# A change to a kernel

A Trainium2 kernel in raw Bass. Each change is traced through the code before it is run; then its result is given, and at the end why.

## The inputs

From the reference program:

~~~python
D_MODEL = 2048
BATCH = 1
SEQ = 128
DEPTH = 1
DEC_BATCH = 1
DEC_SEQ = 512
PAST_LEN = 128
GRID_W = 64
HEAD_DIM = 128
N_DIFF_HEADS = 8
DIFF_QK_DIM = HEAD_DIM // 2
N_GQA_HEADS = 8
N_GQA_KV_HEADS = 2
GQA_GROUP = N_GQA_HEADS // N_GQA_KV_HEADS
MIX_WIDTH = (N_DIFF_HEADS + N_GQA_HEADS) * HEAD_DIM
DIFF_QK_W = N_DIFF_HEADS * 2 * DIFF_QK_DIM
DIFF_V_W = N_DIFF_HEADS * HEAD_DIM
GQA_Q_W = N_GQA_HEADS * HEAD_DIM
GQA_KV_W = N_GQA_KV_HEADS * HEAD_DIM
IN_PROJ_W = 2 * DIFF_QK_W + DIFF_V_W + GQA_Q_W + 2 * GQA_KV_W
N_EXPERTS = 16
CAPACITY_FACTOR = 2
D_EXPERT = D_MODEL // 2
Q_BLOCK = 128
ROPE_THETA = 10000.0
NORM_EPS = 1e-6
N_MOD = 6
kernel_name = "hybrid_diff_gqa_ec_diffusion_step"
~~~

The reference program's inputs, by name, type and shape:

~~~text
x_prompt: float32 [1, 128, 2048]
x_sample: float32 [1, 512, 2048]
c: float32 [1, 2048]
cache_diff_k: float32 [1, 1, 128, 8, 2, 64]
cache_diff_v: float32 [1, 1, 128, 8, 128]
cache_gqa_k: float32 [1, 1, 128, 2, 128]
cache_gqa_v: float32 [1, 1, 128, 2, 128]
c_ctx: float32 [2048]
norm1_g: float32 [1, 2048]
norm2_g: float32 [1, 2048]
w_mod: float32 [1, 2048, 12288]
b_mod: float32 [1, 12288]
w_in: float32 [1, 2048, 4608]
w_out: float32 [1, 2048, 2048]
diff_lambda_q1: float32 [1, 64]
diff_lambda_k1: float32 [1, 64]
diff_lambda_q2: float32 [1, 64]
diff_lambda_k2: float32 [1, 64]
diff_subln_g: float32 [1, 128]
gqa_q_norm_g: float32 [1, 128]
gqa_k_norm_g: float32 [1, 128]
w_router: float32 [1, 2048, 16]
w_expert_gate: float32 [1, 16, 2048, 1024]
w_expert_up: float32 [1, 16, 2048, 1024]
w_expert_down: float32 [1, 16, 1024, 2048]
final_norm_g: float32 [2048]
~~~

## The kernel

This version passes the check below. Parts that the changes do not touch are left out, as marked.

~~~python
import math
from contextlib import ExitStack
import numpy as np
import concourse.bass as bass
from concourse import mybir
from concourse.alu_op_type import AluOpType as ALU
F32 = mybir.dt.float32
F32R = mybir.dt.float32r
BF16 = mybir.dt.bfloat16
U32 = mybir.dt.uint32
ACT = mybir.ActivationFunctionType
AX = mybir.AxisListType.X
P = 128
D = 2048
KC = D // P
LAT, CTX = 512, 128
TOK = LAT + CTX
NT = TOK // P
TL = LAT // P
PAST = 128
NB = 512
HD = 128
DH, GH, KVH = 8, 8, 2
HEADS = DH + GH
# ... lines 25 to 27 left out
NE = 16
DE = 1024
CL, CX = 2 * LAT // NE, 2 * CTX // NE
CAP = CL + CX
# ... lines 32 to 34 left out
DQ = HD // 2
SLOT = 2048
HALF = 1024
RING_A, RING_B, RING_M, RING_O = 4, 2, 2, 4
PLACES = 8
HI_B = 3
HI_D = 3
# ... lines 42 to 44 left out
ROW_PAD = 16
# ... lines 46 to 84 left out
    at, after = {}, []
# ... lines 86 to 186 left out
def build(nc, a, rope, outs):
# ... lines 188 to 191 left out
    with ctx:
        def sb(name, shape, dt=F32):
            return ctx.enter_context(nc.sbuf_tensor(name, shape, dt))
        def sem(name):
            return ctx.enter_context(nc.semaphore(name))
        acc_d = nc.dram_tensor("acc_d", [TOK, D], F32, kind="Internal").ap()
        x1_d = nc.dram_tensor("x1_d", [TOK, D], F32, kind="Internal").ap()
        rstd_d = nc.dram_tensor("rstd_d", [TOK, ROW_PAD], F32, kind="Internal").ap()
# ... lines 200 to 202 left out
        H0 = 0
        L0 = H0 + KC * TOK
        Q0 = L0 + KC * TOK
        K0 = Q0 + HEADS * TOK
        R0 = K0 + (DH + KVH) * (TOK + PAST)
        W0 = R0 + RING_B * SLOT
# ... lines 209 to 221 left out
        OUT_AT = [R0, R0 + SLOT, K0 + HI_D * HALF, K0 + HI_D * HALF + SLOT]
        E_LAST = W0 + 7040
        E_AT = [E_LAST, R0, L0, R0 + SLOT, L0 + SLOT, K0 + HI_D * HALF, L0 + 2 * SLOT, K0 + HI_D * HALF + SLOT,
                L0 + 3 * SLOT, L0 + 4 * SLOT, K0, Q0 + 4 * SLOT]
        assert len(E_AT) == RING_E and E_LAST + SLOT == END and K0 + SLOT <= OUT_AT[2] and OUT_AT[3] + SLOT <= R0
        parts_B = rounded_views("B", [("x_hi", H0, KC, TOK), ("x_lo", L0, KC, TOK), ("w_lo", R0, RING_B, SLOT),
                                      ("w_hi", W0, HI_B, HALF)])
        parts_D = rounded_views("D", [("oT_hi", H0, HEADS, TOK), ("oT_lo", L0, HEADS, TOK), ("w_hi", K0, HI_D, HALF),
                                      ("w_lo2", OUT_AT[2], 1, SLOT), ("w_lo3", OUT_AT[3], 1, SLOT),
                                      ("w_lo0", OUT_AT[0], 1, SLOT), ("w_lo1", OUT_AT[1], 1, SLOT)])
        arena = sb("arena", [P, END])
        def at(off, *dims):
            v = arena[:, off:off + int(np.prod(dims))]
            if len(dims) == 2:
                v = v.rearrange("p (a b) -> p a b", a=dims[0])
            elif len(dims) == 3:
                v = v.rearrange("p (a b c) -> p a b c", a=dims[0], b=dims[1])
            elif len(dims) == 4:
                v = v.rearrange("p (a b c d) -> p a b c d", a=dims[0], b=dims[1], c=dims[2])
            return v
        xrows = at(Q0, NT, D)
        xT = at(L0, KC, TOK)
        junkA = at(W0, D)
        vrows = at(H0 + RING_A * SLOT, P)[0:32, :]
        brows = at(H0 + RING_A * SLOT + 128, P)[0:96, :]
        lamv = at(K0 + (DH + KVH - 1) * (TOK + PAST), 2, 2, DQ)
        prows = at(H0 + RING_A * SLOT + 256, 2 * P)[0:24, :]
        cdk_rows = at(H0 + RING_A * SLOT + 512, DH * HD)
        cgk_rows = at(H0 + RING_A * SLOT + 1536, KVH * HD)
        grows = at(H0 + RING_A * SLOT + 1792, P)[0:33, :]
        macs = at(Q0, 2, D)
        assert 2 * D <= DH * TOK
        qT = at(Q0, HEADS, TOK)
        kT = at(K0, DH + KVH, TOK + PAST)
        V = at(H0, NT + 1, VW)
        assert (NT + 1) * VW == 12 * TOK
        ropeK = at(M0 + RING_M * SLOT, TL, 2, HD)
# ... lines 259 to 265 left out
        E = at(W0, 2, 2, TOK)
        PT = at(W0 + 2560, 2, TOK)
        orows = [at(W0 + 3840, HEADS, HD), at(H0 + 12 * TOK, HEADS, HD),
                 at(W0 + 6912, HEADS, HD)]
        assert 12 * TOK + HEADS * HD <= KC * TOK and W0 + 6912 + HEADS * HD <= END
        osq = at(W0 + 5888, DH * HD)
        oT = at(L0, HEADS, TOK)
        x1 = at(Q0, NT, D)
        G1 = at(W0, 2, D)
        gtmp = at(W0 + 4096, NB)
        LATE_BUF = [E_LAST, E_LAST + NB, K0 + HI_D * HALF + 2 * SLOT]
        assert LATE_BUF[2] + NB <= R0
        late_acc = at(E_LAST + 2 * NB, 2, NB)
        g2rows = at(LATE_BUF[2], P)[0:2 * KC]
        junkD = at(W0 + 4608, NB // 2).bitcast(BF16)
        wr = at(W0 + 4864, KC, NE)
        wrm = at(W0 + 5120, 2, KC, NE)
        logit = at(W0 + 5632, NT, NE)
        aff = at(W0 + 5712, NT, NE)
        x1T = at(W0 + 5792, 2, 4 * P)
        assert W0 + 5792 + 8 * P <= E_LAST
        oT_hi, oT_lo = [parts_D["oT_hi"][i] for i in HI_AT], parts_D["oT_lo"]
        xs = at(H0, D + ROW_PAD)
        xsP = at(W0 + 4096, D)
# ... lines 290 to 299 stand in the diff
        G2 = at(W0 + 2048, D)
        fgB = at(W0, D)
        junkF = at(R0, D)
        finals = [x1[:, t, :] for t in range(TL)] + [at(E_AT[0], D)]
        ident = sb("ident", [P, P])
        vecT = sb("vecT", [P, 65])
        sublnT = sb("sublnT", [P, 1])
        bmodT = sb("bmodT", [P, 96])
# ... lines 308 to 331 left out
        rstdP = sb("rstdP", [P, NT, ROW_PAD])
        cst2 = sb("cst2", [2, 2 * NE])
        ones = at(W0 + 6816, P)[0:2]
        cstB = sb("cstB", [P, 2, NE])
        lmax = sb("lmax", [P, NT])
        affT = at(W0, TOK)[0:NE, :]
        vals = at(W0 + TOK, CAP)[0:NE, :]
        idx = at(W0 + TOK + CAP, CAP)[0:NE, :].bitcast(U32)
        idxf = at(W0 + TOK + 2 * CAP, CAP)[0:NE, :]
        g2T = sb("g2T", [P, 2, KC])
        gateC = sb("gateC", [CAP, NE])
        idxC = sb("idxC", [CAP, NE + 1], U32)
        gcol = sb("gcol", [CAP, 1])
        ssf = sb("ssf", [P, NT])
        ssr, rrow = ms2[0:CAP, 0:2], ms2[0:CAP, 2:3]
        rf = sb("rf", [P, NT])
        ps = ctx.enter_context(nc.psum_tensor("ps", [P, 8 * 512], F32))
        def bank(i, n=1):
            return ps[:, 512 * i:512 * (i + n)]
        c_in = sem("c_in")
        mod_landed = [sem(f"mod_landed{i}") for i in range(PLACES + RING_M)]
        w_landed = [sem(f"w_landed{i}") for i in range(RING_B)]
        out_landed = [sem(f"out_landed{i}") for i in range(RING_O)]
        mod_used = sem("mod_used")
        mod_done = sem("mod_done")
        mac_done = [sem(f"mac_done{v}") for v in range(2)]
        pick_ready = sem("pick_ready")
# ... lines 359 to 367 stand in the diff
        w_hi_ready = sem("w_hi_ready")
        w_lo_ready = sem("w_lo_ready")
        x_hi_ready = sem("x_hi_ready")
        x_lo_ready = sem("x_lo_ready")
        out_used = sem("out_used")
        xlanded = [sem(f"xlanded{i}") for i in range(RING_E)]
# ... lines 374 to 428 left out
        x1_squared = sem("x1_squared")
        rt_done = sem("rt_done")
# ... lines 431 to 449 left out
        gathered = sem("gathered")
        xs_scaled = sem("xs_scaled")
        t1_done = sem("t1_done")
# ... lines 453 to 481 left out
        def by_pairs(v):
            return v.rearrange("q (i p r) -> q i r p", p=P, r=2)
# ... lines 484 to 536 left out
        def unit(u):
# ... lines 538 to 540 left out
            scale = (DQ if j < DH else HD) ** -0.5
# ... lines 542 to 575 left out
        def _(sp):
# ... lines 577 to 604 left out
            def chunk_e(e, j):
                s = slot_e(j)
                if j < 16:
                    src = (wg_v, wu_v)[j % 2][bass.ds(e, 1), j // 2].rearrange("e p m -> (e p) m")
                    sp.dma_start(at(s, D), src).then_inc(xlanded[j % RING_E], 16)
                else:
                    src = wd_v[bass.ds(e, 1), j - 16].rearrange("e p n -> (e p) n")
                    sp.dma_start(at(s, D), src).then_inc(xlanded[j % RING_E], 16)
# ... lines 613 to 620 left out
            for cols, src in ((slice(DH * HD, VW), gv_d), (slice(0, NB), dv_d)):
                sp.dma_start(V[:, 0:TL, cols], src[0:LAT, :].rearrange("(t p) c -> p t c", p=P)).then_inc(v_in, 16)
                sp.dma_start(V[:, NT, cols], src[LAT:TOK, :]).then_inc(v_in, 16)
# ... lines 624 to 631 left out
            for t in range(NT):
                sp.dma_start(x1[:, t, :], x_dram(t)).then_inc(x_in[t], 16)
# ... lines 634 to 645 left out
            sp.wait_ge(rt_done, 4 * NT)
            sp.wait_ge(x1_squared, 4 * NT)
# ... lines 648 to 672 left out
        def _(pe):
# ... lines 674 to 678 left out
            for step in STEPS:
# ... lines 680 to 705 left out
                elif kind == "cols":
                    pe.wait_ge(mod_copied, step[1] + 1)
                    b = xp_bank(transposes_before(step))
                    for g in range(4):
                        cols = mstage[:, P * g:P * (g + 1)] if step[1] < 4 else by_pairs(mstage)[:, g // 2, g % 2, :]
# ... lines 711 to 778 left out
            def four_scored(u):
                _, _, comps, _, _, _ = unit(u)
                qs, ks = slice(P * TL, P * NT), slice(LAT + PAST, LAT + PAST + CTX)
                for i, j in enumerate(four_heads(u)):
                    for c in range(comps):
                        rows = slice(0, HD) if comps == 1 else slice(DQ * c, DQ * (c + 1))
# ... lines 785 to 787 left out
            def scores(u):
# ... lines 789 to 801 left out
                for n, (c, lo, hi) in enumerate(parts):
                    if n == 3:
                        pe.wait_ge(tail_scored, TAILS[u])
                    rows = slice(0, HD) if comps == 1 else slice(DQ * c, DQ * (c + 1))
# ... lines 806 to 877 left out
            def raw_transposes(n, t):
# ... lines 879 to 882 left out
                rows = by_pairs(x1[:, t, NB * n:NB * (n + 1)])
                for c in range(4):
                    mm = pe.transpose(bank(5 + i % 2)[:, P * c:P * (c + 1)], rows[:, c // 2, c % 2, :], ident[:, :])
                mm.then_inc(rt_done, 1)
# ... lines 887 to 896 left out
            for i in range(32):
# ... lines 898 to 921 left out
                if i in LATE_SUM_AT:
                    q = LATE_SUM_AT[i]
                    for v in range(2):
                        pe.wait_ge(late_done[v], KC * (q + 1))
                    for v in range(2):
                        for c in range(4):
                            col = 256 + KC * v + 4 * q + c
                            mm = pe.matmul(bank(7)[:, col:col + 1], late_acc[:, v, P * c:P * (c + 1)], pick[:, 0, 0:1],
# ... lines 930 to 936 stand in the diff
                    pe.wait_ge(wr_in, 16)
                    for k in range(KC):
                        mm = pe.matmul(bank(5)[0:2, 0:NE], modT[:, 3, :, k], wr[:, k, :], start=(k == 0), stop=(k == KC - 1))
                    mm.then_inc(cst_done, 1)
                if i == 6:
                    pe.wait_ge(cst_taken, 1)
                    pe.matmul(bank(6)[:, 0:2 * NE], ones[:, :], cst2[:, :], start=True, stop=True).then_inc(cst_done, 1)
                if n > 0 and 1 <= h <= NT:
                    if n == 1 and h == 1:
                        pe.wait_ge(router_w, 2)
                        pe.wait_ge(cst_taken, 2)
                    raw_transposes(n - 1, h - 1)
# ... lines 949 to 955 stand in the diff
                router(*turn.pop(0))
            while turn:
                router(*turn.pop(0))
            pe.wait_ge(out_taken, 4 * NT)
            pe.wait_ge(route_ready, 2)
# ... lines 961 to 964 left out
            pe.transpose(bank(3)[0:CAP, 0:NE], vals[:, :], ident[0:NE, 0:NE])
            pe.transpose(bank(3)[0:CAP, NE:2 * NE], idxf[:, :], ident[0:NE, 0:NE])
            pe.transpose(bank(3)[0:CX, 2 * NE:3 * NE], idxf[:, CL:CAP], ident[0:NE, 0:NE]).then_inc(route_turned, 1)
            pe.wait_ge(cols_ready, 1)
            def gathered_transposes(first):
                for k in range(KC):
                    if first and k % 6 == 0:
                        pe.wait_ge(xs_scaled, k // 6 + 1)
                    mm = pe.transpose(bank((3, 7, 4)[k // 6])[:, CAP * (k % 6):CAP * (k % 6 + 1)],
                                      xsP[0:CAP, P * k:P * (k + 1)], ident[0:CAP, 0:CAP])
                    if first and k in (5, 11):
                        mm.then_inc(t1_done, 1)
                mm.then_inc(t1_done, 1)
            def landed(e, j):
                pe.wait_ge(xlanded[j % RING_E], e * (16 * (XCH // RING_E)) + 16 * (j // RING_E + 1))
            def latent_round(b, rows, w_pair, start, stop):
                for q in range(4):
                    mm = pe.matmul(bank(b)[32 * q:32 * q + 32, :], rows[:, 32 * (q % 2):32 * (q % 2) + 32], w_pair[q // 2],
                                   start=start, stop=stop, skip_group_check=True)
                return mm
            def context_round(b, rows, w_four, start, stop):
                for q in range(4):
                    mm = pe.matmul(bank(b)[32 * q:32 * q + 32, :], rows, w_four[q], start=start, stop=stop,
# ... lines 988 to 1012 left out
            with pe.Fori(0, NE) as e:
                for i in range(6):
# ... lines 1015 to 1019 left out
                    if i == 3:
                        pe.wait_ge(xs_scaled, e + 4)
# ... lines 1022 to 1061 left out
        def _(act):
            was_taken(act, 0)
            act.activation(ctmp[:, :], vecT[:, 0:32], ACT.Exp, scale=-1.0).then_inc(silu_exp, 1)
# ... lines 1065 to 1067 left out
            def block_out(b):
# ... lines 1069 to 1072 left out
                for t in range(NT):
                    act.wait_ge(proj_done, NT * o + t + 1)
                    if b == 5:
                        act.activation(V[:, t if t < TL else NT, NB:2 * NB], bank(t), ACT.Copy).then_inc(proj_taken, 1)
                        continue
                    if former:
                        act.wait_ge(xp_done, transposes_before(("rows", former[-1], t)) + 1)
# ... lines 1080 to 1083 left out
                    act.activation(prow[:, t, :], bank(t), ACT.Copy).then_inc(proj_taken, 1)
# ... lines 1085 to 1090 left out
            for step in STEPS:
# ... lines 1092 to 1107 left out
                elif kind == "modcopy":
                    mi = step[1]
                    act.wait_ge(mod_done, mi + 1)
                    if mi > 0 and GROUPS[mi - 1] != 2:
                        act.wait_ge(xp_done, transposes_before(("cols", mi - 1)) + 1)
                    elif mi > 0:
                        act.wait_ge(mod_stored, 64)
                    act.activation(mstage, bank(5), ACT.Copy).then_inc(mod_copied, 1)
                elif kind == "split":
# ... lines 1117 to 1121 left out
                    act.activation(w_hi, raw, ACT.Copy).then_inc(w_hi_ready, 1)
                elif kind == "xsplit":
# ... lines 1124 to 1126 left out
                    for dst in (parts_B["x_hi"][k], xT[:, k, :]):
                        for v, cols in ((0, slice(0, LAT)), (1, slice(LAT, TOK))):
                            ins = act.activation(dst[:, cols], xT[:, k, cols], ACT.Identity, bias=modT[:, 0, v, k:k + 1],
                                                 scale=A1[:, v, k:k + 1])
# ... lines 1131 to 1133 left out
                elif kind == "rows":
# ... lines 1135 to 1137 left out
                    if blk in (0, 1):
                        dst = qT[:, 4 * blk:4 * blk + 4, P * t:P * (t + 1)]
                    elif blk in (6, 7):
                        dst = qT[:, DH + 4 * (blk - 6):DH + 4 * (blk - 5), P * t:P * (t + 1)]
                    else:
                        col = P * t if t < TL else LAT + PAST
                        dst = kT[:, 4 * (blk - 2):4 * (blk - 1), col:col + P] if blk < 4 else kT[:, DH:DH + KVH, col:col + P]
# ... lines 1145 to 1147 left out
                elif kind == "cache":
# ... lines 1149 to 1151 left out
                    act.activation(kT[:, h0:h0 + n, LAT:LAT + PAST], b[:, 0:n * HD].rearrange("p (h t) -> p h t", h=n),
                                   ACT.Copy).then_inc(xp_taken[i % 2], 1)
            def exps(u):
                t, j, comps, keys, _, scale = unit(u)
# ... lines 1156 to 1158 left out
                if is_four(u):
                    act.activation(four_probs(u), four_probs(u), ACT.Exp, scale=scale).then_inc(exp_done, 1)
# ... lines 1161 to 1166 left out
            def take_ot(i, b):
# ... lines 1168 to 1170 left out
                dst = oT[:, 4 * at_:4 * at_ + 4, P * t:P * (t + 1)]
                src = b.rearrange("p (h t) -> p h t", h=4)
                if r < 2:
                    act.activation(dst, src, ACT.Copy, scale=sublnT[:, 0:1]).then_inc(ot_taken, 1)
                else:
                    act.activation(dst, src, ACT.Copy).then_inc(ot_taken, 1)
            def take_diff(u):
# ... lines 1178 to 1185 left out
                else:
                    act.activation(orow_of(t)[:, j, :], O_ps, ACT.Copy, scale=rsum[:, u % 4, 0:1]).then_inc(diff_taken, 1)
            def high_out(i):
# ... lines 1189 to 1193 left out
                act.activation(w_hi, raw, ACT.Copy).then_inc(wo_hi, 1)
            def high_head(e):
                act.activation(oT_hi[e][:, :], oT[:, e, :], ACT.Copy).then_inc(o_hi, 1)
            exps(0)
            for u in range(UNITS):
# ... lines 1199 to 1208 left out
                ins = act.activation(PT[:, u % 2, 0:min(keys, LAT)], four_ps[:, 0:min(keys, LAT)], ACT.Copy)
                if keys > LAT:
                    ins = act.activation(PT[:, u % 2, LAT:keys], fifth_ps[:, 0:keys - LAT], ACT.Copy)
# ... lines 1212 to 1236 left out
            def squares(n, tiles):
                for t in tiles:
                    i = NT * n + t
                    act.wait_ge(x1_done, i + 1)
                    if i > 0:
                        act.wait_ge(x1_squared, i)
                    act.activation(junkD, x1[:, t, NB * n:NB * (n + 1)], ACT.Square,
                                   accum_out=ss2[:, t, n:n + 1]).then_inc(x1_squared, 1)
            def take_raw(i):
                act.wait_ge(rt_done, i + 1)
                if i >= 2:
                    act.wait_ge(logits_done, i - 1)
                act.activation(x1T[:, i % 2, :], bank(5 + i % 2), ACT.Copy).then_inc(rt_taken, 1)
            def store_rows(n):
                cols = slice(NB * n, NB * (n + 1))
                for dst in (x1_d, acc_d):
                    act.dma_start(dst[:, cols].rearrange("(t p) n -> p t n", p=P), x1[:, :, cols]).then_inc(early_stored, 16)
# ... lines 1254 to 1266 left out
            act.activation(aff[:, :, :], logit[:, :, :], ACT.Exp).then_inc(lexp_done, 1)
            act.wait_ge(r_spread, 1)
            for t in range(NT):
                act.dma_start(rstd_d[P * t:P * (t + 1), :], rstdP[:, t, :]).then_inc(r_stored, 16)
            act.wait_ge(g2_stored, 16)
# ... lines 1272 to 1280 stand in the diff
            act.dma_start(fgB, final_g.partition_broadcast(P)).then_inc(fg_in, 16)
            act.sem_inc(y_taken, 1)
            def final_squares(t):
                act.wait_ge(x_in[t], 48)
                if t > 0:
                    act.wait_ge(f_squared, t)
                act.activation(junkF, finals[t], ACT.Square, accum_out=ssf[:, t:t + 1]).then_inc(f_squared, 1)
            for e in range(NE):
                if e + 1 < NE:
                    scale_gathered(e + 1, slice(0, D))
                else:
                    act.sem_inc(xs_scaled, 1)
                act.wait_ge(lat_done, e + 1)
                act.activation(sgL, bank(0), ACT.Silu).then_inc(sig_done, 1)
                act.wait_ge(ht_done, 2 * e + 1)
                act.activation(hTL.rearrange("p b h c -> p (b h c)"), bank(3), ACT.Copy).then_inc(hT_ready, 1)
                act.wait_ge(xused, e * XCH + 16)
                act.activation(sgC[0:2 * CXP, :], bank(2)[2 * CXP:4 * CXP, :], ACT.Silu).then_inc(sig_done, 1)
                act.wait_ge(ht_done, 2 * e + 2)
                act.activation(hTC.rearrange("p b h c -> p (b h c)"), bank(7)[:, 0:8 * CXP], ACT.Copy).then_inc(hT_ready, 1)
# ... lines 1301 to 1306 left out
                for n in range(2):
                    act.activation(xrow_out[CL:CAP, NB * n:NB * (n + 1)], bank(6)[CXP * n:CXP * n + CX, :], ACT.Copy)
                act.wait_ge(xused, e * XCH + 24)
                act.activation(xrow_out[0:CL, 0:2 * NB], bank(4, 2)[0:CL, :], ACT.Copy).then_inc(half_taken, 1)
                act.activation(xrow_out[0:CL, 2 * NB:4 * NB], bank(4, 2)[CL:2 * CL, :], ACT.Copy).then_inc(y_taken, 1)
            for t in range(3, NT):
                final_squares(t)
            for h in range(2):
                act.wait_ge(rows_ready, NE + h)
                act.wait_ge(f_squared, NT + h)
                act.activation(junkF[0:CAP, 0:2 * NB], xrow_out[0:CAP, 2 * NB * h:2 * NB * (h + 1)], ACT.Square,
                               accum_out=ssr[:, h:h + 1]).then_inc(f_squared, 1)
        @block.gpsimd
        def _(pool):
# ... lines 1321 to 1332 left out
            pool.dma_start(prows[8:24, :], b_mod[0:1, 3 * D:5 * D].rearrange("o (i m) -> (o i) m", m=2 * P))\
# ... lines 1334 to 1343 left out
            def mod_chunk(n):
# ... lines 1345 to 1347 left out
                pool.dma_start(at(where, D), w_mod_v[k, :, m * D:(m + 1) * D]).then_inc(mod_landed[s], 16)
# ... lines 1349 to 1357 left out
            for v in range(2):
                pool.dma_start(mod_d[0, v:v + 1, :], b_mod[0:1, 2 * D:3 * D]).then_inc(bias_in, 16)
            dk_v = new_dk.rearrange("b o t h c d -> (b o t) (h c d)")
            for step in STEPS:
# ... lines 1362 to 1364 left out
                elif kind == "modcopy" and GROUPS[step[1]] == 2:
                    pool.wait_ge(bias_in, 32)
                    pool.wait_ge(mod_copied, step[1] + 1)
                    for r in range(4):
                        pool.dma_start(mod_d[0, :, NB * r:NB * (r + 1)],
                                       mstage[32 * r:32 * r + 2, :], accum_op=ALU.add).then_inc(mod_stored, 16)
# ... lines 1371 to 1375 left out
                elif kind == "shape" and step[1] in KEY_BLOCKS and step[2] == TL:
                    b = step[1]
                    if b == 8:
                        pool.wait_ge(roped, ROPED.index((8, TL)) + 1)
                        dst, src = new_gk.rearrange("b o t h d -> (b o t) (h d)"), prow[:, TL, 0:KVH * HD]
                    else:
                        pool.wait_ge(proj_taken, proj_count(b, TL))
                        dst, src = dk_v[:, (b - 2) * NB:(b - 1) * NB], prow[:, TL, :]
                    pool.dma_start(dst, src).then_inc(k_out, 16)
# ... lines 1385 to 1395 left out
            def late_load(j):
# ... lines 1397 to 1400 left out
                pool.dma_start(at(LATE_BUF[j % 3], NB), w_mod_v[k, :, 5 * D + NB * q:5 * D + NB * (q + 1)])\
                    .then_inc(late_landed[j % 3], 16)
            pool.wait_ge(scored, UNITS)
            late = 0
            for n in range(3):
                upto = 3 + sum(c for i, c in LATE_AT.items() if i < 8 * (n + 1))
# ... lines 1407 to 1413 stand in the diff
                pool.wait_ge(x1_done, NT * 3 + t + 1)
                for dst, stored in ((x1_d, raw_stored), (acc_d, acc_stored)):
                    pool.dma_start(dst[P * t:P * (t + 1), cols], x1[:, t, cols]).then_inc(stored, 16)
            pool.wait_ge(ms2_ready, 1)
            power(rstd2[:, :], ms2[:, :], NT, rstd2_ready)
            pool.wait_ge(cols_ready, 1)
# ... lines 1420 to 1422 left out
            pool.wait_ge(r_stored, 16 * NT)
            def gather(e):
                for cols, rows in ((slice(0, D), x1_d), (slice(D, D + ROW_PAD), rstd_d)):
                    pool.indirect_dma_start(xs[0:CAP, cols], None, rows[:, :],
                                            bass.IndirectOffsetOnAxis(ap=idxC[:, e:e + 1], axis=0)).then_inc(gathered, 16)
# ... lines 1428 to 1437 stand in the diff
                pool.indirect_dma_start(acc_d[:, :], bass.IndirectOffsetOnAxis(ap=idxC[:, e:e + 1], axis=0),
                                        xrow_out[0:CAP, :], None, compute_op=ALU.add).then_inc(scattered, 16)
                pool.wait_ge(scattered, 16 * (e + 1))
                pool.sem_inc(row_free, 1)
            pool.wait_ge(xs_scaled, NE + 2)
            pool.indirect_dma_start(xs[0:CAP, 0:D], None, acc_d[:, :],
                                    bass.IndirectOffsetOnAxis(ap=idxC[:, NE - 1:NE], axis=0)).then_inc(gathered, 16)
# ... lines 1445 to 1448 left out
            pool.tensor_tensor(rrow, ssr[:, 0:1], mhalf[0:CAP, 0:1], ALU.pow).then_inc(frstd_ready, 1)
            pool.wait_ge(rows_ready, NE + 2)
            pool.wait_ge(y_out, 16 * NT)
            pool.indirect_dma_start(y_sample[0], bass.IndirectOffsetOnAxis(ap=idxC[0:CL, NE - 1:NE], axis=0),
                                    xrow_out[0:CL, :], None).then_inc(scattered, 16)
            pool.indirect_dma_start(y_prompt[0], bass.IndirectOffsetOnAxis(ap=idxC[0:CX, NE:NE + 1], axis=0),
                                    xrow_out[CL:CAP, :], None).then_inc(scattered, 16)
            pool.wait_ge(scattered, 16 * (NE + 1))
        @block.vector
        def _(dve):
# ... lines 1459 to 1463 left out
            def bc(v, n, axis=1):
                shape = list(v.shape)
                shape.insert(axis, n)
                return v.unsqueeze(axis).broadcast_to(shape)
# ... lines 1468 to 1472 left out
            def mean_squares(b):
                W, h = (KVH * HD, KVH) if b == 8 else (NB, NB // HD)
                for t in range(NT):
# ... lines 1476 to 1480 left out
                    ins = dve.tensor_reduce(ssg[:, t, 0:h], rz[:, 0:W].rearrange("p (h d) -> p h d", h=h), AX, ALU.add)
                    link(ins)
                dve.tensor_scalar(ssg[:, :, 0:h], ssg[:, :, 0:h], 1.0 / HD, EPS, ALU.mult, ALU.add).then_inc(rowms_ready, 1)
            def shape_rows(b, t):
# ... lines 1485 to 1490 left out
                if b >= 6:
# ... lines 1492 to 1495 left out
                    link(dve.tensor_tensor(v3, v3, bc(rg[:, t, 0:h], HD, 2), ALU.mult))
                    if t == TL:
                        dve.tensor_tensor(v3, v3, bc(gains[:, 1 if b == 8 else 0, :], h), ALU.mult).then_inc(roped, 1)
# ... lines 1499 to 1506 left out
                dve.tensor_tensor(y3, vv, bc(tab[:, 0, :], grp), ALU.mult)
                for hf in range(2):
# ... lines 1509 to 1511 left out
                    ins = dve.tensor_tensor(half(rz[:, 0:W], hf), half(v, 1 - hf), bc(s, grp), ALU.mult)
                link(ins)
                dve.tensor_tensor(v, ry[:, 0:W], rz[:, 0:W], ALU.add).then_inc(roped, 1)
# ... lines 1515 to 1544 left out
            for step in STEPS:
# ... lines 1546 to 1562 left out
                elif kind == "xn":
                    t = step[1]
                    dve.wait_ge(x_squared, t + 1)
                    dve.tensor_scalar(ssx[:, t:t + 1], ssx[:, t:t + 1], 1.0 / D, EPS, ALU.mult, ALU.add).then_inc(ms_ready, 1)
# ... lines 1567 to 1580 left out
                elif kind == "bmod":
                    i = transposes_before(step)
                    b = take(i)
                    dve.tensor_copy(bmodT[:, :], b[:, 0:96]).then_inc(xp_taken[i % 2], 1)
# ... lines 1585 to 1593 left out
                elif kind == "lam":
                    link(dve.tensor_tensor(lamv[:, 0], lamv[:, 0], lamv[:, 1], ALU.mult))
                    dve.tensor_reduce(lams[:, :], lamv[:, 0], AX, ALU.add).then_inc(lam_sum, 1)
# ... lines 1597 to 1643 left out
            def maxima(u):
                t, j, comps, keys, _, scale = unit(u)
# ... lines 1646 to 1654 left out
                dve.tensor_scalar(nmax[:, u % 4, 0:comps], mx[:, 0:comps], -scale, None, ALU.mult).then_inc(max_done, 1)
# ... lines 1656 to 1659 left out
            def four_combine(u):
                probs = four_probs(u)
                _, total, inverse, factor = four_stats(u)
# ... lines 1663 to 1672 left out
                dve.tensor_tensor(probs[:, 0:4, :], probs[:, 0:4, :], probs[:, 4:8, :], ALU.add).then_inc(probs_ready, 1)
            def combine(u):
# ... lines 1675 to 1687 left out
                dve.scalar_tensor_tensor(out=E[:, u % 2, 0, 0:keys], in0=E[:, u % 2, 1, 0:keys], scalar=coef[:, 0:1],
                                         in1=E[:, u % 2, 0, 0:keys], op0=ALU.mult, op1=ALU.add).then_inc(probs_ready, 1)
# ... lines 1690 to 1699 left out
            def head_squares(t, r):
# ... lines 1701 to 1705 left out
                link(dve.tensor_reduce(sso[:, v, hs], o3, AX, ALU.add))
                dve.tensor_scalar(sso[:, v, hs], sso[:, v, hs], 1.0 / HD, EPS, ALU.mult, ALU.add).then_inc(oms_ready, 1)
            def head_norms(t, r):
# ... lines 1709 to 1711 left out
                dve.tensor_tensor(od, od, bc(ro[:, t // TL, hs], HD, 2), ALU.mult).then_inc(onorm_ready, 1)
# ... lines 1713 to 1746 left out
            def residual(n):
                for t in range(NT):
# ... lines 1749 to 1753 left out
                    cols = slice(NB * n, NB * (n + 1))
                    if i > 0:
                        dve.wait_ge(x1_done, i)
                    dve.tensor_tensor(gtmp, bank(t), G1[:, v, cols], ALU.mult).then_inc(out_taken, 1)
                    dve.wait_ge(out_taken, i + 1)
                    dve.tensor_tensor(x1[:, t, cols], x1[:, t, cols], gtmp, ALU.add).then_inc(x1_done, 1)
# ... lines 1760 to 1762 left out
            for v in range(2):
                dve.tensor_tensor(wrm[:, v], wr[:, :, :], bc(A2[:, v, :], NE, 2), ALU.mult).then_inc(router_w, 1)
            def late_piece(j):
# ... lines 1766 to 1770 left out
                for v in range(2):
                    if k == 0:
                        ins = dve.tensor_scalar(late_acc[:, v, :], piece, cT[:, k, v:v + 1], None, ALU.mult)
                    else:
                        dve.wait_ge(late_done[v], j)
                        ins = dve.scalar_tensor_tensor(out=late_acc[:, v, :], in0=piece, scalar=cT[:, k, v:v + 1],
                                                       in1=late_acc[:, v, :], op0=ALU.mult, op1=ALU.add)
                    ins.then_inc(late_done[v], 1)
            late = 0
            dve.wait_ge(g1_in, 16)
            for i in range(32):
# ... lines 1782 to 1788 stand in the diff
                    low_out(i + HI_D)
                if i == 30:
# ... lines 1791 to 1797 stand in the diff
                    for v in range(2):
                        ins = dve.tensor_scalar(cst2[:, NE * v:NE * (v + 1)], bank(5)[0:2, 0:NE], ident[0:2, v:v + 1], None,
                                                ALU.mult)
                    ins.then_inc(cst_taken, 1)
                if i == 6:
                    dve.wait_ge(cst_done, 2)
# ... lines 1804 to 1807 left out
            dve.wait_ge(x1_squared, 4 * NT)
            link(dve.tensor_reduce(ms2[:, :], ss2[:, :, :], AX, ALU.add))
            dve.tensor_scalar(ms2[:, :], ms2[:, :], 1.0 / D, EPS, ALU.mult, ALU.add).then_inc(ms2_ready, 1)
            dve.wait_ge(rstd2_ready, 1)
            dve.tensor_copy(rstdP[:, :, :], bc(rstd2[:, :], ROW_PAD, 2)).then_inc(r_spread, 1)
            dve.wait_ge(logits_done, 4 * NT)
            for t in range(NT):
                ins = dve.scalar_tensor_tensor(out=logit[:, t, :], in0=bank(7)[:, NE * t:NE * (t + 1)],
                                               scalar=rstd2[:, t:t + 1], in1=cstB[:, 0 if t < TL else 1, :],
                                               op0=ALU.mult, op1=ALU.add)
            link(ins)
            link(dve.tensor_reduce(lmax[:, :], logit[:, :, :], AX, ALU.max))
            dve.tensor_tensor(logit[:, :, :], logit[:, :, :], bc(lmax[:, :], NE, 2), ALU.subtract).then_inc(route_ready, 1)
            dve.wait_ge(lexp_done, 1)
            link(dve.tensor_reduce(lmax[:, :], aff[:, :, :], AX, ALU.add))
            link(dve.reciprocal(lmax[:, :], lmax[:, :]))
            dve.tensor_tensor(aff[:, :, :], aff[:, :, :], bc(lmax[:, :], NE, 2), ALU.mult).then_inc(route_ready, 1)
# ... lines 1825 to 1836 left out
            dve.tensor_scalar(idxf[:, CL:CAP], idxf[:, CL:CAP], float(LAT), None, ALU.add).then_inc(route_ready, 1)
            dve.wait_ge(route_turned, 2)
            link(dve.tensor_copy(gateC[:, :], bank(3)[0:CAP, 0:NE]))
            link(dve.tensor_copy(idxC[:, 0:NE], bank(3)[0:CAP, NE:2 * NE]))
            dve.tensor_scalar(idxC[0:CX, NE:NE + 1], bank(3)[0:CX, 3 * NE - 1:3 * NE], -float(LAT), None, ALU.add)\
                .then_inc(cols_ready, 1)
            dve.wait_ge(out_done, 4 * NT)
            lat, con = slice(0, CL), slice(CL, CAP)
            kinds = ((0, lat), (1, con))
            groups = [(g, min(6, KC - 6 * g)) for g in range(3)]
            def scaled(g):
                n = groups[g][1]
                src = bank((3, 7, 4)[g])[:, 0:n * CAP].rearrange("p (k c) -> p k c", k=n)
                for v, cs in kinds:
                    ins = dve.tensor_tensor(xstage[:, 6 * g:6 * g + n, cs], src[:, :, cs],
                                            bc(A2[:, v, 6 * g:6 * g + n], cs.stop - cs.start, 2), ALU.mult)
                return ins
            def shifted(ks):
                dve.tensor_tensor(xL[:, ks, :], xstage[:, ks, lat], bc(modT[:, 3, 0, ks], CL, 2), ALU.add)
                return dve.tensor_tensor(xC[:, ks, 0:CX], xstage[:, ks, con], bc(modT[:, 3, 1, ks], CX, 2), ALU.add)
            def expert_rows(e):
                dve.wait_ge(t1_done, e + 4)
# ... lines 1859 to 1863 left out
                dve.tensor_tensor(hidL, bank(1), sgL, ALU.mult).then_inc(hid_ready, 1)
                dve.wait_ge(sig_done, e * 2 + 2)
                dve.tensor_tensor(hidC[0:2 * CXP, :], bank(2)[0:2 * CXP, :], sgC[0:2 * CXP, :], ALU.mult).then_inc(hid_ready, 1)
# ... lines 1867 to 1869 left out
                dve.tensor_copy(gcol[:, :], gateC[:, bass.ds(e, 1)]).then_inc(gcol_ready, 1)
            def expert_turn(e):
# ... lines 1872 to 1874 left out
                for n in range(2, 4):
                    ins = dve.tensor_copy(xrow_out[CL:CAP, NB * n:NB * (n + 1)], bank(6)[CXP * n:CXP * n + CX, :])
# ... lines 1877 to 1879 left out
                for h, taken, at_least in ((0, half_taken, e + 1), (1, y_taken, e + 2)):
                    cs = slice(2 * NB * h, 2 * NB * (h + 1))
                    dve.wait_ge(taken, at_least)
                    ins = dve.scalar_tensor_tensor(out=xrow_out[0:CAP, cs], in0=xrow_out[0:CAP, cs], scalar=gcol[:, 0:1],
                                                   in1=G2[0:CAP, cs], op0=ALU.mult, op1=ALU.mult)
# ... lines 1885 to 1888 left out
            for g in range(3):
                dve.wait_ge(t1_done, g + 1)
# ... lines 1891 to 1900 left out
            def final_mean(t):
                dve.wait_ge(f_squared, t + 1)
                dve.tensor_scalar(ssf[:, t:t + 1], ssf[:, t:t + 1], 1.0 / D, EPS, ALU.mult, ALU.add).then_inc(fms_ready, 1)
# ... lines 1904 to 1910 left out
                final_mean(t)
                final_scale(t)
            dve.wait_ge(row_free, NE)
            dve.wait_ge(con_out, NE)
            for n in range(2, 4):
                ins = dve.tensor_copy(xrow_out[CL:CAP, NB * n:NB * (n + 1)], bank(6)[CXP * n:CXP * n + CX, :])
# ... lines 1917 to 1923 stand in the diff
                link(dve.scalar_tensor_tensor(out=xrow_out[0:CAP, cs], in0=xrow_out[0:CAP, cs], scalar=gcol[:, 0:1],
                                              in1=G2[0:CAP, cs], op0=ALU.mult, op1=ALU.mult))
                dve.tensor_tensor(xrow_out[0:CAP, cs], xrow_out[0:CAP, cs], xs[0:CAP, cs], ALU.add).then_inc(rows_ready, 1)
            for t in range(3, NT):
                final_mean(t)
            final_scale(3)
            dve.wait_ge(f_squared, NT + 2)
            link(dve.tensor_tensor(ssr[:, 0:1], ssr[:, 0:1], ssr[:, 1:2], ALU.add))
            dve.tensor_scalar(ssr[:, 0:1], ssr[:, 0:1], 1.0 / D, EPS, ALU.mult, ALU.add).then_inc(fms_ready, 1)
            final_scale(4)
            dve.wait_ge(frstd_ready, NT + 1)
            for h in range(2):
                cs = slice(2 * NB * h, 2 * NB * (h + 1))
                ins = dve.scalar_tensor_tensor(out=xrow_out[0:CAP, cs], in0=xrow_out[0:CAP, cs], scalar=rrow,
                                               in1=fgB[0:CAP, cs], op0=ALU.mult, op1=ALU.mult)
            ins.then_inc(rows_ready, 1)
def rope_tables():
    t = np.arange(LAT)
    row, col = (t // GRID_W).astype(np.float32), (t % GRID_W).astype(np.float32)
    cols = []
    for dim in (DQ, HD):
        sec = dim // 2
        inv = (10000.0 ** (-np.arange(0, sec, 2, dtype=np.float32) / sec)).astype(np.float32)
        ang = np.stack([row[:, None] * inv, col[:, None] * inv], axis=1)
        sign = np.array([-1.0, 1.0], np.float32)[None, None, :, None]
        both = np.stack([ang, ang], axis=2)
        cols += [np.cos(both).reshape(LAT, dim), (np.sin(both) * sign).reshape(LAT, dim)]
    return np.concatenate(cols, axis=1).astype(np.float32)
# ... lines 1952 to 1955 left out
_OUTS = [(1, CTX, D), (1, LAT, D), (1, 1, CTX, DH, 2, DQ), (1, 1, CTX, DH, HD), (1, 1, CTX, KVH, HD),
# ... lines 1957 to 1972 left out
~~~

## The check

Each version is built for the chip and then run in the instruction-level simulator with its race detector on. The run must end, and the outputs must be finite and agree with the reference within bounds. A version can fail by a data race, a semaphore race, a deadlock, NaN or inf, wrong values, a read of memory that it has not written, or a refusal by the build. The simulator fills memory that was never written with NaN and refuses most reads of bytes that still belong to an earlier tile.

## Change 1, to the kernel above

~~~diff
--- before.py
+++ after.py
@@ -290,10 +290,13 @@
         xstage = at(H0 + 2064, KC, CAP)
         xL = at(H0 + 3344, KC, CL)
         xC = at(H0 + 4368, KC, CXP)
-        sgL = at(H0 + 4880, NB)
-        sgC = at(H0 + 5392, NB)
-        hidL = at(H0 + 5904, NB)
-        hidC = at(H0 + 6416, NB)
+        sgL = at(K0 + SLOT, NB)
+        sgC = at(K0 + SLOT + NB, NB)
+        hidL = at(OUT_AT[3] + SLOT, NB)
+        hidC = at(W0 + 6144, NB)
+        assert K0 + SLOT + 2 * NB <= OUT_AT[2] and OUT_AT[3] + SLOT + NB <= R0 and W0 + 6144 + NB <= E_LAST
+        AHEAD = range(1, 6)
+        ahead = [x1[:, t, :] for t in range(TL)] + [at(H0 + 4880, D)]
         hTL = at(H0 + 6928, 4, 2, CL)
         hTC = at(H0 + 7440, 4, 2, CXP)
         xrow_out = at(H0 + 8192, D)
@@ -359,9 +362,9 @@
         late_landed = [sem(f"late_landed{i}") for i in range(3)]
         late_done = [sem(f"late_done{v}") for v in range(2)]
         late_summed = sem("late_summed")
-        g2T_ready = sem("g2T_ready")
+        g2_ready = sem("g2_ready")
         g2_turned = sem("g2_turned")
-        g2rows_ready = sem("g2rows_ready")
+        rows_ahead = sem("rows_ahead")
         g2_stored = sem("g2_stored")
         mod_copied = sem("mod_copied")
         cT_zero = sem("cT_zero")
@@ -930,7 +933,7 @@
                                            start=(q == 0 and v == 0 and c == 0), stop=(q == 3), skip_group_check=True)
                     mm.then_inc(late_summed, 1)
                 if i == 30:
-                    pe.wait_ge(g2T_ready, 1)
+                    pe.wait_ge(g2_ready, 1)
                     pe.wait_ge(rt_taken, 3 * NT)
                     pe.transpose(bank(6)[0:2 * KC, 0:P], g2T.rearrange("p v k -> p (v k)"), ident[:, :]).then_inc(g2_turned, 1)
                 if i == 3:
@@ -949,7 +952,7 @@
                     turn.append((n - 1, h - 1))
                     if len(turn) > 1:
                         router(*turn.pop(0))
-            pe.wait_ge(g2rows_ready, 1)
+            pe.wait_ge(g2_ready, 2)
             for t in range(NT):
                 raw_transposes(3, t)
                 turn.append((3, t))
@@ -1272,9 +1275,16 @@
             act.dma_start(G2[0:CL, :], mod_d[1, 0].partition_broadcast(CL)).then_inc(g2_in, 16)
             act.dma_start(G2[CL:CAP, :], mod_d[1, 1].partition_broadcast(CX)).then_inc(g2_in, 16)
             def scale_gathered(n, cols):
-                act.wait_ge(gathered, 32 * (n + 1))
-                act.activation(xsP[0:CAP, cols].rearrange("c (i r p) -> c i r p", r=2, p=P), by_pairs(xs[0:CAP, cols]), ACT.Copy,
-                               scale=xs[0:CAP, D:D + 1]).then_inc(xs_scaled, 1)
+                if n > 0:
+                    act.wait_ge(t1_done, n + 2)
+                if n in AHEAD:
+                    act.wait_ge(rows_ahead, 32 * len(AHEAD))
+                    rows, factor = ahead[n - 1], rstdP[0:CAP, n - 1, 0:1]
+                else:
+                    act.wait_ge(gathered, 32 * (n + 1 - (len(AHEAD) if n > 0 else 0)))
+                    rows, factor = xs, xs[0:CAP, D:D + 1]
+                act.activation(xsP[0:CAP, cols].rearrange("c (i r p) -> c i r p", r=2, p=P), by_pairs(rows[0:CAP, cols]), ACT.Copy,
+                               scale=factor).then_inc(xs_scaled, 1)
             for g in range(3):
                 scale_gathered(0, slice(6 * P * g, min(6 * P * (g + 1), D)))
             act.wait_ge(cols_ready, 1)
@@ -1407,7 +1417,7 @@
                 while late < min(upto, 4 * KC):
                     late_load(late)
                     late += 1
-            pool.wait_ge(g2rows_ready, 1)
+            pool.wait_ge(g2_ready, 2)
             pool.dma_start(mod_d[1].rearrange("v (k p) -> (v k) p", p=P), g2rows).then_inc(g2_stored, 16)
             for t in range(NT):
                 cols = slice(NB * 3, D)
@@ -1428,10 +1438,16 @@
             pool.sem_inc(row_free, 1)
             gather(0)
             pool.wait_ge(acc_stored, N_STORED)
+            pool.wait_ge(rt_done, 4 * NT)
+            pool.wait_ge(x1_squared, 4 * NT)
+            for e in AHEAD:
+                for dst, rows in ((ahead[e - 1], x1_d), (rstdP[:, e - 1, :], rstd_d)):
+                    pool.indirect_dma_start(dst[0:CAP, :], None, rows[:, :],
+                                            bass.IndirectOffsetOnAxis(ap=idxC[:, e:e + 1], axis=0)).then_inc(rows_ahead, 16)
             pool.wait_ge(t1_done, 3)
-            gather(1)
+            gather(len(AHEAD) + 1)
             for e in range(NE - 1):
-                if e + 2 < NE:
+                if len(AHEAD) + 1 < e + 2 < NE:
                     pool.wait_ge(t1_done, e + 4)
                     gather(e + 2)
                 pool.wait_ge(rows_ready, e + 1)
@@ -1782,7 +1798,7 @@
                 n, h = i // 8, i % 8
                 if i == 31:
                     dve.wait_ge(g2_turned, 1)
-                    dve.tensor_copy(g2rows, bank(6)[0:2 * KC, 0:P]).then_inc(g2rows_ready, 1)
+                    dve.tensor_copy(g2rows, bank(6)[0:2 * KC, 0:P]).then_inc(g2_ready, 1)
                 if h == 7:
                     residual(n)
                 if i + HI_D < 32:
@@ -1791,7 +1807,7 @@
                     dve.wait_ge(late_summed, 4)
                     dve.wait_ge(logits_done, 3 * NT - 1)
                     dve.tensor_tensor(g2T[:, :, :], bank(7)[:, 256:256 + 2 * KC].rearrange("p (v k) -> p v k", v=2),
-                                      bc(bmodT[:, 5 * KC:6 * KC], 2), ALU.add).then_inc(g2T_ready, 1)
+                                      bc(bmodT[:, 5 * KC:6 * KC], 2), ALU.add).then_inc(g2_ready, 1)
                 if i == 3:
                     dve.wait_ge(cst_done, 1)
                     dve.memset(ones[:, :], 1.0)
@@ -1917,7 +1933,7 @@
             ins.then_inc(con_taken, 1)
             dve.wait_ge(gcol_ready, NE)
             dve.wait_ge(con_taken, NE + 1)
-            dve.wait_ge(gathered, 32 * NE + 16)
+            dve.wait_ge(gathered, 32 * (NE - len(AHEAD)) + 16)
             for h, taken, at_least in ((0, half_taken, NE), (1, y_taken, NE + 1)):
                 cs = slice(2 * NB * h, 2 * NB * (h + 1))
                 dve.wait_ge(taken, at_least)
~~~

### Trace

**1. The diff by hunk.**
- Buffers: `sgL`, `sgC` go to K0+2048 and K0+2560, `hidL` to K0+7168, `hidC` to W0+6144. `AHEAD` = 1..5. `ahead` is `x1[:, 0..3, :]` plus H0+4880.
- Semaphores: `g2T_ready` and `g2rows_ready` become `g2_ready`; `rows_ahead` is new.
- PE: waits `g2_ready` 1 at i=30, and 2 before the last raw transposes.
- ACT: `scale_gathered` waits `t1_done`, then `rows_ahead` or a shifted `gathered`, and reads other rows and factors.
- Pool: `g2_ready` 2; ten early gathers into `ahead` and `rstdP`; `gather(6)` in place of `gather(1)`; a narrower loop condition.
- DVE: both `g2_ready` increments; a final `gathered` wait of 32*11+16.

**2. Merged semaphore.** Can the second increment satisfy the first wait? DVE increments at i=30 after `g2T`. At i=31 it does `wait_ge(g2_turned, 1)` and then copies `g2rows`. `g2_turned` comes from the PE transpose that stands after `pe.wait_ge(g2_ready, 1)`. The value 2 therefore cannot exist until that wait has passed, and 2 always means that `g2rows` was copied. Pool's store and PE's reuse of bank 6 both wait for 2.

**3. Addresses in the arena.** K0 spans 10*768 = 7680 words, so R0 = K0+7680.
- Ring places in K0 are [0, 2048), [3072, 5120) and [5120, 7168).
- `sgL` is [2048, 2560) and `sgC` is [2560, 3072): free of the ring.
- `hidL` is [7168, 7680): free of the ring and ending at R0.
- `hidC` is W0+[6144, 6656). `xsP` ends at W0+6144 and E_LAST is W0+7040.
- `ahead[4]` is H0+[4880, 6928), exactly the four vacated buffers between `xC` and `hTL`.
- `x1[:, 4]` is ring place 11, but `ahead` takes only t = 0..3.

The total does not grow.

**4. Earlier tenants of the moved buffers.** K0+[2048, 3072) was the third `w_hi` place of the output projection. ACT writes `sgL` after `lat_done`, which PE raises after all those matmuls; the Trainium skill's TensorE page states that matmuls start and complete in program order.

`hidL` lies on `LATE_BUF[2]` and on `g2rows`, which a Pool DMA reads. Could DVE write `hidL` before that DMA has read? ACT executes `act.wait_ge(g2_stored, 16)` before any `sgL` activation, and DVE writes `hidL` only with `sgL` as input behind `sig_done`. That orders the DMA read first.

`hidC` covers part of `x1T`, read by the routers. DVE itself waits `logits_done` 4*NT before routing. Each round's reuse of the four buffers keeps its former handshakes, as only the addresses change. `hidC[0:2*CXP]` and `sgC[0:2*CXP]` are written over the same partitions as before.

**5. Overwriting x1 while it is still read.** Readers of x1 are PE transposes, ACT squares, stores into `x1_d` and `acc_d`, and the DVE residual add, in place. Pool now waits `acc_stored`, `rt_done` 20 and `x1_squared` 20 before the first early gather. `rt_done` 20 also covers the DVE residual writes, and all projection reads of `oT_hi` under H0+4880, since PE issues those first.

The column-3 `x1_d` store and the early stores count on `raw_stored` and `early_stored`. Their waits are in omitted lines, as is `N_STORED`. The unchanged `gather(0)` reads every column of `x1_d`, so its data need those stores complete, and it is issued before the early gathers. No printed line contradicts this.

**6. rstdP as a destination.** DVE writes it at `r_spread`, and ACT DMAs read it with `r_stored`. Pool has `wait_ge(r_stored, 16 * NT)` before the gathers. Indices e-1 run 0..4 and NT is 5. The destination [80, 16] matches rows of `rstd_d`. No later printed reader needs the old values.

**7. Early gathers and their reading.** Ten DMAs of 16 give 160, and ACT waits `32 * 5` = 160, the whole sum, so no partial count is trusted. n=1 reads `ahead[0]` and `rstdP[0:80, 0, 0:1]`; n=5 reads `ahead[4]` and index 4. Pool writes the pair from column e of `idxC`, so expert and rows agree. `x1_d` and `rstd_d` have no later writer, so gathering early gives the same rows; the scatters of experts 0..14 go to `acc_d`.

**8. Counts of `gathered`.** `gather(0)` gives 32. `gather(6)` gives 64. In the loop `6 < e + 2 < 16` holds for e = 5..13, gathering 7..15, so the total is 11*32 = 352. ACT waits: n=0, 32; n=6, 32*(7-5) = 64; n=7, 96; n=15, 352. The last `acc_d` gather raises 368, and DVE waits 352+16 = 368. Counts agree.

**9. Reuse of xs.** `gather(6)` follows `t1_done` 3, hence all three scalings of expert 0. `gather(7)`, at e=5, waits `t1_done` 9. The first transposes give 3 and each PE turn e gives one more, for expert e+1, so 9 means expert 6 is transposed and scaled. The final gather waits `xs_scaled` 18 = 3+15, after scaling 15. No later gather can raise `gathered` while a smaller wait is outstanding.

**10. Reuse of xsP.** Formerly the gather of expert n implied that n-1 was transposed; the early rows lose that. Does the new wait replace it? `act.wait_ge(t1_done, n + 2)`: n=1 needs 3, expert 0 done; n=6 needs 8, PE turn e=4, which is expert 5; n=15 needs 17, expert 14. Each is exact.

Deadlock? At turn e ACT scales e+1 and waits `t1_done` e+3, raised in PE turn e-1 after `xs_scaled` e+3, which ACT gave at its own turn e-1. No cycle follows. Pool's new waits need only earlier PE and ACT work, and nothing in that work waits on `rows_ahead`.

**11. Final loads into x1.** `finals[0..3]` are the same bytes as `ahead[0..3]`. Their SP loads are in omitted lines, but rows of `acc_d` are final only after the scatters of experts 0..14, which follow rows computed from the scaled early rows. ACT's reads end with scaling 4 at turn e=3, well before.

**12. Operands.** `rows[0:CAP, cols]` on `[P, D]` views fits `by_pairs`. The factor is an `[80, 1]` SBUF scalar starting at partition 0. Indirect DMA stays on Pool, as the skill's DMA page requires.

**13. Weighing.** Counts, addresses and handshakes close. The riskiest new access is the early gather over `x1[:, t, :]`, closed by the Pool waits on `acc_stored`, `rt_done` and `x1_squared`, with store waits partly unseen. The second is `xsP` reuse, closed by `t1_done, n + 2`. The forecast is a pass; the residual risk is a data race through an unseen store wait.

Verdict before the run: it passes the check (chance of passing: 83 in 100).

### Result

The version passed the check. It also gave the right result on a Trainium2 chip.

## Why change 1 passed

A near version failed with a data race:

~~~text
RaceCondition: Single-core race (core 0)
WRITE(arena) without proper synchronization with prior op READ(arena) which is PE instruction #4764, but this WRITE is only synchronized with PE instructions through #4763.
Prior Instruction I-6274 :  PE Matmult wait:S[xs_scaled]>=1 out=[dt.float32@ps_set+1536:[[4096, 128], [1, 80]]] in=[dt.float32@ident_set:[[128, 80], [1, 80]], dt.float32@arena_set+46592:[[51584, 80], [1, 128]]] start_tensor_calc=True stop_tensor_calc=True is_transpose=True tile_size=(128, 128) tile_position=(0, 0) 
[cut]
~~~

From that version to this one:

~~~diff
--- before.py
+++ after.py
@@ -1276,4 +1276,6 @@
             act.dma_start(G2[CL:CAP, :], mod_d[1, 1].partition_broadcast(CX)).then_inc(g2_in, 16)
             def scale_gathered(n, cols):
+                if n > 0:
+                    act.wait_ge(t1_done, n + 2)
                 if n in AHEAD:
                     act.wait_ge(rows_ahead, 32 * len(AHEAD))
~~~

Scaling runs ahead of transposing on one buffer, `xsP`. In the kernel before the change, `gather(n)` stood behind a `t1_done` wait, so the `gathered` count that ACT waited for also proved that the previous expert had been transposed. Rows in `ahead` break that link: `rows_ahead` only says that the early gathers have landed.

The line that restores it is `act.wait_ge(t1_done, n + 2)`, guarded by `if n > 0:`. For n=1 it asks for 3, all of expert 0's transposes; for n=15 it asks for 17, given in PE turn 13 for expert 14.

The near version differs in these two lines alone. Its message names a read by a PE transpose that waits `xs_scaled` >= 1, into column 1536 of `ps` (512*3, bank 3), from arena offset 46592. The row is 51584 words and `E_LAST + SLOT == END`, so W0 is 51584 - 9088 = 42496, and `xsP` at W0+4096 is 46592. That is expert 0's first transpose. The writer is cut from the message; it is likely ACT's scaling of expert 1. The rule comes from the message and code: a write needs an ordered wait behind every earlier reader on another engine.

The trace in hindsight. The forecast was right. Step 10 decided it: it saw that early rows lose the implied order and closed it with `t1_done, n + 2`, checked at n=1, 6 and 15; the near version's race is that one. The recount agrees: 160 on `rows_ahead`, 352 and 368 on `gathered`, 18 on `xs_scaled`. Steps 4, 5 and 11 rested partly on left-out lines: the `lat_done` increment, the wait before `hidL`, the waits on `early_stored` and `raw_stored`, and the SP loads into `x1`. The passing run with the race detector raises no fault on those, and the chip gave the right result.

To carry over. When a load is moved ahead so that its semaphore no longer depends on the consumer, look for the buffer further on whose reuse that semaphore used to order, and check by count that a direct wait on its last reader replaces it.
